# MoE dispatch in the two-layer conv/GLA trunk: key transpose placement, row-index computation, startup semaphores

A Trainium2 kernel in raw Bass, reviewed for correctness before it was run.

## The reference

~~~python
import jax, jax.numpy as jnp
from jax import lax
import numpy as np
D_MODEL = 1024
BATCH = 1
SEQ = 256
DEPTH = 2
CONV_CH = 512
CONV_K = 3
GLA_HEADS = 4
GLA_DK = 64
GLA_DV = 128
GLA_KW = GLA_HEADS * GLA_DK
GLA_VW = GLA_HEADS * GLA_DV
GLA_RANK = 16
GLA_TAU = 16.0
GLA_CHUNK = 64
N_BRANCH = 2
IN_SIZES = (CONV_CH, CONV_CH, CONV_CH, GLA_KW, GLA_KW, GLA_VW, GLA_VW, GLA_RANK, D_MODEL, D_MODEL)
IN_COLS = 3 * CONV_CH + 2 * GLA_KW + 2 * GLA_VW + GLA_RANK + 2 * D_MODEL
D_FF = 2816
N_EXPERTS = 8
TOP_K = 2
D_FF_EXPERT = 3584
N_DENSE = (DEPTH + 1) // 2
N_MOE = DEPTH // 2
EPS = 1e-6
kernel_name = "hybrid_conv_gla_moe_block"
def rmsnorm(x, g):
    xf = x.astype(jnp.float32)
    y = xf * lax.rsqrt(jnp.mean(xf * xf, axis=-1, keepdims=True) + EPS)
    return (y * g.astype(jnp.float32)).astype(x.dtype)
def short_conv(u, w):
    c = u.shape[-1]
    return lax.conv_general_dilated(u, w.astype(u.dtype)[:, None, :], window_strides=(1,),
                                    padding=[(CONV_K - 1, 0)],
                                    dimension_numbers=("NWC", "WIO", "NWC"),
                                    feature_group_count=c)
def gla(q, k, v, log_a):
    bn, t, h, dk = q.shape
    dv = v.shape[-1]
    L = GLA_CHUNK
    n = t // L
    def to_chunks(z):
        return z.astype(jnp.float32).reshape(bn, n, L, h, z.shape[-1]).transpose(1, 0, 3, 2, 4)
    qc, kc, vc, gc = (to_chunks(z) for z in (q * (dk ** -0.5), k, v, log_a))
    causal = jnp.tril(jnp.ones((L, L), dtype=bool))
    def step(S, inp):
        q_, k_, v_, g_ = inp
        b = jnp.cumsum(g_, axis=-2)
        o_inter = jnp.einsum("bhlk,bhkv->bhlv", q_ * jnp.exp(b), S)
        diff = b[:, :, :, None, :] - b[:, :, None, :, :]
        decay = jnp.exp(jnp.where(causal[:, :, None], diff, -jnp.inf))
        scores = jnp.einsum("bhik,bhjk,bhijk->bhij", q_, k_, decay)
        o = o_inter + jnp.einsum("bhij,bhjv->bhiv", scores, v_)
        b_last = b[:, :, -1:, :]
        S = jnp.exp(b_last[:, :, 0, :])[..., None] * S + jnp.einsum(
            "bhjk,bhjv->bhkv", k_ * jnp.exp(b_last - b), v_)
        return S, o
    S0 = jnp.zeros((bn, h, dk, dv), jnp.float32)
    _, o = lax.scan(step, S0, (qc, kc, vc, gc))
    return o.transpose(1, 0, 3, 2, 4).reshape(bn, t, h, dv)
def token_mixer(hn, w_in, w_a2, b_a, conv_w, gla_norm_g, w_branch, w_out):
    bn, t, _ = hn.shape
    p = hn @ w_in
    idx, acc = [], 0
    for s in IN_SIZES[:-1]:
        acc += s
        idx.append(acc)
    xc, gb_c, gc_c, q, k, v, g_out, a_low, gate_a, gate_b = jnp.split(p, idx, axis=-1)
    y_a = gb_c * short_conv(gc_c * xc, conv_w)
    log_a = jax.nn.log_sigmoid((a_low @ w_a2 + b_a).astype(jnp.float32)) / GLA_TAU
    o = gla(q.reshape(bn, t, GLA_HEADS, GLA_DK), k.reshape(bn, t, GLA_HEADS, GLA_DK),
            v.reshape(bn, t, GLA_HEADS, GLA_DV), log_a.reshape(bn, t, GLA_HEADS, GLA_DK))
    o = rmsnorm(o, gla_norm_g).astype(hn.dtype).reshape(bn, t, GLA_VW)
    y_b = o * jax.nn.silu(g_out)
    ya_d = y_a @ w_branch[0]
    yb_d = y_b @ w_branch[1]
    merged = jax.nn.sigmoid(gate_a) * ya_d + jax.nn.sigmoid(gate_b) * yb_d
    return merged @ w_out
def swiglu(h, w_gate, w_up, w_down):
    return (jax.nn.silu(h @ w_gate) * (h @ w_up)) @ w_down
def moe(h, w_router, w_gate, w_up, w_down):
    logits = (h @ w_router).astype(jnp.float32)
    top_l, top_i = lax.top_k(logits, TOP_K)
    top_w = jax.nn.softmax(top_l, axis=-1)
    gates = jnp.sum(jax.nn.one_hot(top_i, N_EXPERTS, dtype=jnp.float32) * top_w[..., None],
                    axis=-2).astype(h.dtype)
    y = jnp.zeros_like(h)
    for e in range(N_EXPERTS):
        y = y + gates[..., e:e + 1] * swiglu(h, w_gate[e], w_up[e], w_down[e])
    return y
def setup_inputs(seed: int = 0) -> dict:
    key = jax.random.key(seed)
    ks = jax.random.split(key, 24)
    f32 = jnp.float32
    def nrm(k, shape, fan_in):
        return jax.random.normal(k, shape, f32) * (fan_in ** -0.5)
    def gain(k, shape):
        return 1.0 + 0.02 * jax.random.normal(k, shape, f32)
    return {
        "x": jax.random.normal(ks[0], (BATCH, SEQ, D_MODEL), f32),
        "ln1_g": gain(ks[1], (DEPTH, D_MODEL)),
        "w_in": nrm(ks[2], (DEPTH, D_MODEL, IN_COLS), D_MODEL),
        "w_a2": nrm(ks[3], (DEPTH, GLA_RANK, GLA_KW), GLA_RANK),
        "b_a": 0.1 * jax.random.normal(ks[4], (DEPTH, GLA_KW), f32),
        "conv_w": nrm(ks[5], (DEPTH, CONV_K, CONV_CH), CONV_K),
        "gla_norm_g": gain(ks[6], (DEPTH, GLA_DV)),
        "w_branch": nrm(ks[7], (DEPTH, N_BRANCH, CONV_CH, D_MODEL), CONV_CH),
        "w_out": nrm(ks[8], (DEPTH, D_MODEL, D_MODEL), D_MODEL),
        "ln2_g": gain(ks[9], (DEPTH, D_MODEL)),
        "ffn_w_gate": nrm(ks[10], (N_DENSE, D_MODEL, D_FF), D_MODEL),
        "ffn_w_up": nrm(ks[11], (N_DENSE, D_MODEL, D_FF), D_MODEL),
        "ffn_w_down": nrm(ks[12], (N_DENSE, D_FF, D_MODEL), D_FF),
        "w_router": nrm(ks[13], (N_MOE, D_MODEL, N_EXPERTS), D_MODEL),
        "moe_w_gate": nrm(ks[14], (N_MOE, N_EXPERTS, D_MODEL, D_FF_EXPERT), D_MODEL),
        "moe_w_up": nrm(ks[15], (N_MOE, N_EXPERTS, D_MODEL, D_FF_EXPERT), D_MODEL),
        "moe_w_down": nrm(ks[16], (N_MOE, N_EXPERTS, D_FF_EXPERT, D_MODEL), D_FF_EXPERT),
        "final_g": gain(ks[17], (D_MODEL,)),
    }
def reference(x, ln1_g, w_in, w_a2, b_a, conv_w, gla_norm_g, w_branch, w_out, ln2_g,
              ffn_w_gate, ffn_w_up, ffn_w_down, w_router, moe_w_gate, moe_w_up, moe_w_down,
              final_g):
    for l in range(DEPTH):
        x = x + token_mixer(rmsnorm(x, ln1_g[l]), w_in[l], w_a2[l], b_a[l], conv_w[l],
                            gla_norm_g[l], w_branch[l], w_out[l])
        h = rmsnorm(x, ln2_g[l])
        j = l // 2
        if l % 2 == 0:
            x = x + swiglu(h, ffn_w_gate[j], ffn_w_up[j], ffn_w_down[j])
        else:
            x = x + moe(h, w_router[j], moe_w_gate[j], moe_w_up[j], moe_w_down[j])
    return rmsnorm(x, final_g)
_drawn_inputs = setup_inputs
def setup_inputs(seed=0):
    import zlib
    import numpy as np
    out = dict(_drawn_inputs(seed))
    spreads = {}
    factors = {}
    for name, (base, spread) in spreads.items():
        noise = np.random.default_rng([zlib.crc32(name.encode()), seed]).standard_normal(out[name].shape)
        drawn = base * np.exp(spread * noise) if base else spread * noise
        out[name] = __import__('jax').numpy.asarray(drawn.astype(out[name].dtype))
    for name, factor in factors.items():
        out[name] = (out[name] * factor).astype(out[name].dtype)
    return out
~~~

## The kernel before

This version failed with a data race:

~~~text
PsumBankConflict: PSUM bank conflict (core 0): DVE READ(bank3) and the earlier PE WRITE(bank3) both use PSUM bank 3, partitions 0-31, and nothing orders them: the earlier instruction is PE instruction #4458 and engine DVE is only synchronized with PE instructions through #4449. Two engines may not access one 2048-byte PSUM bank within the same 32-partition quadrant at the same time, reads included and whether or not their bytes overlap (here partitions 0-31 on PE and 0-13 on DVE): the bank is one single-ported RAM per partition and the hardware does not arbitrate. On trn2 the NEFF runs to completion and NRT reports TRAINIUM_NC_ERROR_TYPE_PSUM_COLLISION (NRT_EXEC_COMPLETED_WITH_ERR, code 1004), a colliding read can return corrupted data and a colliding Activation or DVE write is mostly dropped; measured for every pairing of a PE write, an Activation read or write and a DVE read or write in one block, clean across quadrants and across banks. Order the two with a semaphore wait, or put them on different banks. (neuron-cc's scheduler fences such pairs, in a pass concourse does not run; Tile serializes the accesses to each PSUM bank.)
Prior Instruction I-7453 :  PE Matmult out=[dt.float32@bank3_set:[[512, 32], [1, 256]]] in=[dt.float32@mem_set+20480:[[29192, 128], [128, 8], [1, 32]], dt.float32@mem_set+22016:[[29192, 128], [1, 32]]] start_tensor_calc=True stop_tensor_calc=False tile_size=(128, 32) tile_position=(0, 0) 
[cut]
~~~

Parts that the change does not touch are left out, as marked.

~~~python
from contextlib import ExitStack
import numpy as np
import concourse.bass as bass
from concourse import mybir
F32 = mybir.dt.float32
F32R = mybir.dt.float32r
I32 = mybir.dt.int32
F16 = mybir.dt.float16
ALU = mybir.AluOpType
ACT = mybir.ActivationFunctionType
AX = mybir.AxisListType
P = 128
D = 1024
SEQ = 256
TB = SEQ // P
KT = D // P
DEPTH = 2
CONV = 512
CB = CONV // P
TAPS = 3
HEADS = 4
DK = 64
DV = 128
KW = HEADS * DK
VW = HEADS * DV
HP = HEADS // 2
RANK = 16
TAU = 16.0
L = 64
NCH = SEQ // L
FF = 2816
NE = 8
TOPK = 2
FFE = 3584
EPS = 1e-6
LEVELS = [32, 16, 8, 4, 2, 1]
NL = len(LEVELS)
CHUNK = 2048
PIECE = CHUNK // 2
R = 6
H = 6
C_X, C_GB, C_GC = 0, CONV, 2 * CONV
C_Q = 3 * CONV
C_K = C_Q + KW
C_V = C_K + KW
C_GO = C_V + VW
C_AL = C_GO + VW
C_GA = C_AL + RANK
C_GBR = C_GA + D
WIN = ([("q", C_Q), ("k", C_K), ("v0", C_V), ("v1", C_V + 256), ("xc0", C_X), ("xc1", C_X + 256),
# ... lines 51 to 53 left out
MIX_CHUNKS = 1 + len(WIN) + 4 + 4
MIX_PIECES = 2 * MIX_CHUNKS
UNIT_NAMES = (["alow"] + [w[0] for w in WIN] + [f"ya{n}" for n in range(4)] + [f"yb{n}" for n in range(4)]
              + [f"wo{n}" for n in range(4)])
UNIT = {name: n for n, name in enumerate(UNIT_NAMES)}
UNIT_PIECES = {"alow": 2, **{w[0]: 4 + 2 * n for n, w in enumerate(WIN)}, "ya0": 44, "ya1": 44, "ya2": 46, "ya3": 46,
               "yb0": 48, "yb1": 48, "yb2": 50, "yb3": 50, "wo0": 56, "wo1": 56, "wo2": 58, "wo3": 58}
N_TURNED = 10
STEPS = FF // 256
FFN_PIECES = 6 * STEPS
WIDTH = [1024, 1024, 1024, 512]
OFF = [0, 1024, 2048, 3072]
ESTEPS = len(WIDTH)
LAST = ESTEPS - 1
PART = [w // P for w in WIDTH]
G_AT = [0, 16, 40, 64]
U_AT = [8, 24, 48]
D_AT = [32, 56, 72, 80]
HALF = CHUNK // 2
ITEM_HALVES = 84
RM = 21
W_HALVES = 9
MOE_AT = [R * CHUNK + HALF * p for p in range(W_HALVES)] + [CHUNK + HALF * p for p in range(10)] + [0, HALF]
def loaded(n):
    if G_AT[LAST] <= n < D_AT[LAST - 1]:
        return 2 * (n % 2 == 0)
    return 1
SLOTS = 96
GROUPS = SLOTS // 32
LV = (SEQ - 1) // SLOTS
EXTRA = (SEQ * TOPK) // (SLOTS + 1)
MAX_ITEMS = NE + EXTRA
QUARTERS = 4
QW = D // QUARTERS
MIX_BASE = [0, MIX_PIECES + FFN_PIECES]
FFN_BASE = MIX_PIECES
MOE_BASE = 2 * MIX_PIECES + FFN_PIECES
assert sum(WIDTH) == FFE and ITEM_HALVES % RM == 0 and MOE_BASE // 2 % R == MOE_AT[W_HALVES] // CHUNK
K_ID, K_PW = 0, 128
K_BASE = K_PW + HEADS
K_TRI, K_ONE, K_IOTA, K_RESET = (K_BASE + P * n for n in range(4))
K_LVL = K_RESET + SEQ
K_REV = K_LVL + (NL + 1) * L
K_EID = K_REV + NE
K_END = K_EID + NE
K_ROW = K_END
K_SLOT = K_ROW + SEQ
K_ALL = K_SLOT + GROUPS
def constants():
# ... lines 103 to 116 left out
    c[:, K_ROW:K_ROW + SEQ] = QUARTERS * np.arange(SEQ)[None, :] + a[:, None] // 32
    c[:, K_SLOT:K_SLOT + GROUPS] = 32 * np.arange(GROUPS)[None, :] + a[:, None] % 32 + 1
    return c
def trunk(nc, x_d, ln1_d, w_in_d, w_a2_d, small_d, gla_g_d, w_br_d, w_out_d, ln2_d, fg_d, fu_d, fd_d,
          w_r_d, eg_d, eu_d, ed_d, fin_d, const_d, out_d):
    with ExitStack() as ctx:
        def sb(name, shape, dt=F32):
            return ctx.enter_context(nc.sbuf_tensor(name, shape, dt))
        def sem(name):
            return ctx.enter_context(nc.semaphore(name))
        bank = [ctx.enter_context(nc.psum_tensor(f"bank{n}", [P, 512], F32)) for n in range(8)]
        WORK = 16904
        mem = sb("mem", [P, R * CHUNK + WORK])
        def raw(slot, first=0, size=CHUNK):
            if isinstance(slot, int):
                return mem[:, slot * CHUNK + first:slot * CHUNK + first + size]
            return mem[:, bass.ds(slot * CHUNK + first, size)]
        w_hi = sb("w_hi", [P, H, PIECE], F32R)
        w_lo = sb("w_lo", [P, H, PIECE], F32R)
# ... lines 136 to 147 left out
        KEYS = MAX_ITEMS + 1
        LATE = W_HALVES * HALF + 3 * 768
        KEY_AT = LATE + SEQ // 2
        FETCH_AT = KEY_AT + KEYS * SEQ // 2
        hn_rows = nc.dram_tensor("hn_rows", (SEQ * QUARTERS, QW), F32, kind="Internal").ap()
        key_cols = nc.dram_tensor("key_cols", (KEYS, SEQ), F16, kind="Internal").ap()
# ... lines 154 to 167 left out
        gs = carve(2048, TB, VW)
        qe, ke = carve(3072, NL, SEQ), carve(4608, NL, SEQ)
        yb = carve(3072, TB, VW)
        exd = carve(6144, NL + 1, SEQ)
        kdT, qiT = carve(8192, HP, SEQ), carve(8704, HP, SEQ)
        u = carve(9216, CB, SEQ + 2)
        cv = carve(10248, CB, SEQ)
        kd = carve(9216, TB, HP, P)
        st = carve(9728, NCH - 1, HP, DV)
        sc = carve(10496, TB, HEADS, L)
        bb, zz, la = carve(11272, HP, SEQ), carve(11784, HP, SEQ), carve(12296, HP, SEQ)
        eb = la
        al = carve(10248, SEQ)
        KEPT = WORK - 4096
        assert KEPT >= max(R * CHUNK, 12808)
        hn = carve(KEPT, TB, D)
        gate = carve(KEPT, 2, KT, SEQ)
        sg = carve(KEPT + 2048, 512)
        hf = carve(KEPT + 2560, 2, 512)
        rt = carve(KEPT + 3584, 512)
        lt = hf[0:NE, 0, 0:SEQ]
        ex = carve(W_HALVES * HALF, GROUPS, KT, 32)
        eh = [carve(W_HALVES * HALF + 768 * n, 768) for n in (1, 2)]
        key_line = carve(LATE, SEQ // 2)[0:KEYS, :].bitcast(F16)
        key_rows = carve(KEY_AT, KEYS * SEQ // 2).bitcast(F16).rearrange("p (i t) -> p i t", i=KEYS)
        fetched = carve(FETCH_AT, GROUPS * QW)
        slot_const = carve(FETCH_AT + GROUPS * QW, SEQ + GROUPS)
        row_of, slot_of = slot_const[:, 0:SEQ], slot_const[:, SEQ:SEQ + GROUPS]
        assert FETCH_AT + GROUPS * QW + SEQ + GROUPS <= KEPT + 2048
        row_sum, row_f = rt[:, 0:SEQ], rt[:, SEQ:SEQ + GROUPS]
        row_i = rt[:, SEQ + GROUPS:SEQ + 2 * GROUPS].bitcast(I32)
        msg = carve(KEPT + 2048, 768)
        mhf = carve(KEPT + 2816, 768)
        def mixed(n, h):
            return bank[n][:, :].rearrange("p (g h n) -> p g h n", g=2, h=2)[:, :, h, :]
        def moe_half(n, size=1):
            at = MOE_AT[n % RM]
            return mem[:, at:at + size * HALF]
        small = sb("small", [P, DEPTH, CB * TAPS + HP])
        wa2 = sb("wa2", [RANK, DEPTH, KW])
        glag = sb("glag", [P, DEPTH, DV])
        ss = sb("ss", [P, 2 * TB])
        ms = sb("ms", [P, TB])
        rs = sb("rs", [P, TB])
        oss = sb("oss", [P, TB, HEADS])
        ors = sb("ors", [P, TB, HEADS])
        keys = sb("keys", [P, TB, MAX_ITEMS + 1])
        gates = sb("gates", [P, TB, MAX_ITEMS + 1])
        items = sb("items", [P, 1 + MAX_ITEMS], I32)
        ident = const[:, K_ID:K_ID + P]
        ones = const[:, K_ONE:K_ONE + P]
        params_in = sem("params_in")
        base_in, mix_in = sem("base_in"), sem("mix_in")
        x_in = [sem("x_in0"), sem("x_in1")]
        gain_in = sem("gain_in")
        raw_in = [sem(f"raw_in{n}") for n in range(R)]
        moe_in = [sem(f"moe_in{n}") for n in range(RM)]
        half_used = sem("half_used")
        hi_done, lo_done, piece_used = sem("hi_done"), sem("lo_done"), sem("piece_used")
        turned = sem("turned")
# ... lines 228 to 251 left out
        perm_done, gather_full, ex_done, pt_done = (sem(n) for n in (
            "perm_done", "gather_full", "ex_done", "pt_done"))
        keys_turned, keys_copied = sem("keys_turned"), sem("keys_copied")
        hn_out, keys_out, keys_in, rows_sum, rows_done, fetch_in = (sem(n) for n in (
            "hn_out", "keys_out", "keys_in", "rows_sum", "rows_done", "fetch_in"))
        esg_done, ehf_done, eh_done = (sem(n) for n in ("esg_done", "ehf_done", "eh_done"))
        ey_h, ey_l, scat_full, scat_done = (sem(n) for n in (
            "ey_h", "ey_l", "scat_full", "scat_done"))
        stored = sem("stored")
        def turns(ap, parts=2):
# ... lines 262 to 281 left out
        NORM_TURNED = [N_TURNED * (n // 2) + 6 * (n % 2) for n in range(4)]
        block = ctx.enter_context(nc.Block())
        @block.sync
        def _(sp):
# ... lines 286 to 345 left out
            def load_item(e, free):
# ... lines 347 to 352 left out
                for s in range(LAST):
                    cols = slice(OFF[s], OFF[s] + WIDTH[s])
                    for w, first in ((eg_d, G_AT[s]), (eu_d, U_AT[s])):
                        for k in range(KT):
                            put(first + k, kn(w, k, 1, cols))
                    if s:
                        for n in range(PART[s - 1]):
                            put(D_AT[s - 1] + n, kn(ed_d, OFF[s - 1] // P + n, 1, slice(0, D)))
                for k in range(0, KT, 2):
                    n = G_AT[LAST] + k
                    free(n + 1)
                    for h, w in enumerate((eg_d, eu_d)):
# ... lines 365 to 369 left out
            def free_first(n):
# ... lines 371 to 374 left out
                else:
                    sp.wait_ge(half_used, n - RM + 2)
            load_item(0, free_first)
            with sp.Fori(1, NE) as i:
                load_item(i, lambda n: sp.wait_ge(half_used, ITEM_HALVES * i + n - RM + 2))
            load_gain(4, fin_d)
            sp.wait_ge(routed, 1)
            n_items = sp.value_load(items[0:1, 0:1], min_val=NE, max_val=MAX_ITEMS)
            with sp.If(n_items > NE):
                with sp.Fori(NE, n_items) as i:
                    e = sp.value_load(items[0:1, bass.ds(i + 1, 1)], min_val=0, max_val=NE - 1)
                    load_item(e, lambda n: sp.wait_ge(half_used, ITEM_HALVES * i + n - RM + 2))
            for n in range(2 * TB):
                t, cols = n // 2, slice(512 * (n % 2), 512 * (n % 2) + 512)
# ... lines 389 to 392 left out
        def _(act):
# ... lines 394 to 417 left out
            def norm_squares(n, parts, done=0):
                for p in parts:
# ... lines 420 to 426 left out
                    nc.scalar.activation(hn[:, p // 2, cols], x[:, p // 2, cols], ACT.Square,
                                         accum_out=ss[:, p:p + 1]).then_inc(sq_done, 1)
            def norm_transposed(n, parts):
                for m in parts:
# ... lines 431 to 433 left out
            for l in range(DEPTH):
# ... lines 435 to 486 left out
                for t in range(TB):
                    act.wait_ge(o_full, TB * l + t + 1)
                    for h in range(HEADS):
                        ins = nc.scalar.activation(yb[:, t, h * DV:(h + 1) * DV], bank[6 + t][:, h * DV:(h + 1) * DV],
                                                   ACT.Square, accum_out=oss[:, t, h:h + 1])
                    ins.then_inc(o_sq, 1)
                after(21)
# ... lines 494 to 509 left out
                if l == 0:
# ... lines 511 to 519 left out
                    with act.Fori(0, (STEPS - 1) // 2) as r:
                        for s in range(2):
                            first = q0 + 4 + 6 * s
                            def loop_split(lo, hi, first=first):
                                for n in range(lo, hi):
                                    q = first + H + n
                                    split(q, turn=16 * r + 16 * (q // 2 // R + 1), used=12 * r + q - H + 1)
                            loop_split(0, 2)
                            act.wait_ge(piece_used, 12 * r + first + 2)
                            nc.scalar.activation(sg[:, :], bank[0][:, :], ACT.Silu).then_inc(sg_done, 1)
                            loop_split(2, 4)
# ... lines 531 to 536 left out
            act.wait_ge(dif_done, 1)
            nc.scalar.activation(rt[:, 64:66], rt[:, 66:68], ACT.Exp).then_inc(pex_done, 1)
            def output_split(used):
                act.wait_ge(half_used, used)
                nc.scalar.copy(ys_hi[:, 0:512], bank[4][:, :]).then_inc(ey_h, 1)
                nc.scalar.copy(ys_hi[:, 512:768], bank[5][:, 0:256]).then_inc(ey_h, 1)
            act.wait_ge(routed, 1)
            n_items = act.value_load(items[0:1, 0:1], min_val=NE, max_val=MAX_ITEMS)
            with act.Fori(0, n_items) as i:
                def gate_silu(s):
                    act.wait_ge(half_used, ITEM_HALVES * i + G_AT[s] + 8 + 1)
                    if s:
                        act.wait_ge(ehf_done, 2 * ESTEPS * i + 2 * s)
# ... lines 550 to 563 left out
        def _(dve):
# ... lines 565 to 640 left out
            for l in range(DEPTH):
# ... lines 642 to 703 left out
                def scores(batch):
                    h, first = batch // 2, 4 * (batch % 2)
                    if batch == 0:
                        step(nc.vector.memset(sc[:, :, :, :], 0.0))
                    dve.wait_ge(sc_full, 4 * l + batch + 1)
                    for m in range(first, min(first + 4, NL + 1)):
                        mask = const[:, K_LVL + m * L:K_LVL + (m + 1) * L].bitcast(I32)
                        at = (m - first) * TB * L
                        for a in range(2):
                            if m == NL:
# ... lines 714 to 841 left out
            def r2(at):
                return rt[:, at:at + TB]
            def r8(at):
                return rt[:, at:at + TB * NE].rearrange("p (b e) -> p b e", b=TB)
            lg, one1, one2, tmp = r8(0), r8(16), r8(32), r8(48)
            m1, m2, k1, pex, dif, p1, p2 = r2(68), r2(70), r2(72), r2(64), r2(66), r2(74), r2(76)
            mask, over, run, cnt = r8(80), rt[:, 96:112], rt[:, 112:128], rt[:, 128:136]
            sel = rt[:, 136:136 + EXTRA * LV * NE].rearrange("p (n e) -> p n e", n=EXTRA)
            fitems = rt[:, 216:216 + 1 + MAX_ITEMS]
            deep = rt[:, 232:232 + EXTRA]
            prod = rt[:, 240:240 + 3 * EXTRA * LV * NE].rearrange("p (m n e) -> p m n e", m=3, n=EXTRA)
            rev = const[:, K_REV:K_REV + NE]
            dve.wait_ge(lg_full, 1)
# ... lines 855 to 858 left out
            def pick(logits, best, one):
                step(nc.vector.tensor_reduce(best, logits, AX.X, ALU.max))
                for t in range(TB):
                    ins = nc.vector.scalar_tensor_tensor(out=tmp[:, t, :], in0=logits[:, t, :], scalar=best[:, t:t + 1],
                                                         in1=rev, op0=ALU.is_equal, op1=ALU.mult)
                step(ins)
                step(nc.vector.tensor_reduce(k1, tmp, AX.X, ALU.max))
                for t in range(TB):
                    ins = nc.vector.tensor_scalar(one[:, t, :], rev, k1[:, t:t + 1], None, ALU.is_equal)
                step(ins)
            pick(lg, m1, one1)
# ... lines 870 to 879 left out
            for t in range(TB):
                ins = nc.vector.tensor_scalar(perm[:, t, :], const[:, K_IOTA:K_IOTA + SLOTS], keys[:, t, 0:1], None,
                                              ALU.is_equal)
            ins.then_inc(perm_done, 1)
            for v in range(LV):
# ... lines 885 to 889 left out
            for n in range(EXTRA):
                ins = nc.vector.scalar_tensor_tensor(out=sel[:, n, :], in0=run, scalar=float(n + 1), in1=over,
                                                     op0=ALU.is_equal, op1=ALU.mult)
            step(ins)
            step(nc.vector.tensor_reduce(deep, sel[:, :, NE:LV * NE], AX.X, ALU.add))
            def picked(pairs):
                for n, (src, _) in enumerate(pairs):
                    ins = nc.vector.tensor_tensor(prod[:, n, :, :].rearrange("p n (v e) -> p (n v) e", e=NE),
                                                  sel.rearrange("p n (v e) -> p (n v) e", e=NE),
                                                  src.unsqueeze(1).to_broadcast([P, EXTRA * LV, NE]), ALU.mult)
                step(ins)
                for n, (_, dst) in enumerate(pairs):
                    ins = nc.vector.tensor_reduce(dst, prod[:, n, :, :], AX.X, ALU.add)
                step(ins)
            picked([(keys[:, t, 0:NE], keys[:, t, NE:NE + EXTRA]) for t in range(TB)]
                   + [(const[:, K_EID:K_EID + NE], fitems[:, 1 + NE:1 + NE + EXTRA])])
            for t in range(TB):
                ins = nc.vector.scalar_tensor_tensor(out=keys[:, t, NE:NE + EXTRA], in0=deep, scalar=-float(SLOTS),
                                                     in1=keys[:, t, NE:NE + EXTRA], op0=ALU.mult, op1=ALU.add)
            step(ins)
            step(nc.vector.tensor_scalar(keys[:, :, NE:NE + EXTRA], keys[:, :, NE:NE + EXTRA], -float(SLOTS), None, ALU.add))
            nc.vector.tensor_copy(items[:, :], fitems).then_inc(routed, 1)
            ex_flat = ex.rearrange("p g k s -> p (g k s)")
            def slot_rows(i):
                def keys_of(j):
                    return key_rows[:, bass.ds(j, 1), :].rearrange("p m t -> p (m t)")
                dve.wait_ge(keys_in, 32)
                for g in range(GROUPS):
                    ins = nc.vector.tensor_scalar(perm_t[:, g * SEQ:(g + 1) * SEQ], keys_of(i), slot_of[:, g:g + 1], None,
                                                  ALU.is_equal)
                ins.then_inc(pt_done, 1)
                for g in range(GROUPS):
                    ins = nc.vector.scalar_tensor_tensor(out=row_sum, in0=keys_of(i + 1), scalar=slot_of[:, g:g + 1],
                                                         in1=row_of, op0=ALU.is_equal, op1=ALU.mult,
                                                         accum_out=row_f[:, g:g + 1])
                    step(ins)
                nc.vector.tensor_copy(row_i, row_f).then_inc(rows_done, 1)
            def fetched_turn(i):
                dve.wait_ge(fetch_in, 16 * GROUPS * i)
                nc.vector.transpose(ex_flat, fetched).then_inc(ex_done, 1)
            def output_split(count):
                dve.wait_ge(ey_h, count + 1)
                nc.vector.tensor_tensor(ys_lo[:, 0:512], bank[4][:, :], ys_hi[:, 0:512].bitcast(F32), ALU.subtract)
                dve.wait_ge(ey_h, count + 2)
                nc.vector.tensor_tensor(ys_lo[:, 512:768], bank[5][:, 0:256], ys_hi[:, 512:768].bitcast(F32), ALU.subtract
                                        ).then_inc(ey_l, 1)
            def residual(n, count, i):
                t, half = n // 2, n % 2
                dve.wait_ge(scat_full, count + 1)
                for q in (2 * half, 2 * half + 1):
                    cols = slice(256 * q, 256 * q + 256)
                    ins = nc.vector.scalar_tensor_tensor(out=x[:, t, cols], in0=bank[4 + q][:, 256 * t:256 * t + 256], scalar=gates[:, t, i],
                                                         in1=x[:, t, cols], op0=ALU.mult, op1=ALU.add)
                ins.then_inc(scat_done, 1)
            dve.wait_ge(gather_full, 1)
            nc.vector.transpose(ex_flat[:, 0:512], bank[0][:, :])
            dve.wait_ge(gather_full, 2)
            nc.vector.transpose(ex_flat[:, 512:768], bank[1][:, 0:256]).then_inc(ex_done, 1)
            dve.wait_ge(pex_done, 1)
            step(nc.vector.tensor_scalar(p1, pex, 1.0, None, ALU.add))
            step(nc.vector.reciprocal(p1, p1))
            step(nc.vector.tensor_tensor(p2, pex, p1, ALU.mult))
            for t in range(TB):
                ins = nc.vector.tensor_scalar(gates[:, t, 1:1 + NE], one1[:, t, :], p1[:, t:t + 1], None, ALU.mult)
            step(ins)
# ... lines 955 to 959 left out
            dve.wait_ge(keys_turned, 1)
            nc.vector.tensor_copy(key_line, bank[3][0:KEYS, SEQ:2 * SEQ]).then_inc(keys_copied, 1)
            dve.wait_ge(routed, 1)
            n_items = dve.value_load(items[0:1, 0:1], min_val=NE, max_val=MAX_ITEMS)
            with dve.Fori(0, n_items) as i:
                def hidden(s):
                    used, silu = (U_AT[s] if s < LAST else G_AT[s]) + 8, 2 * ESTEPS * i + 2 * s
                    dve.wait_ge(half_used, ITEM_HALVES * i + used + 1)
                    two, one = WIDTH[s] // 2, WIDTH[s] // 4
                    dve.wait_ge(esg_done, silu + 1)
# ... lines 970 to 998 left out
        def _(pool):
            chain = [0]
            def step(ins):
                chain[0] += 1
                ins.then_inc(pool_step, 1)
                pool.wait_ge(pool_step, chain[0])
            def root(n):
                for t in range(TB):
                    pool.wait_ge(ms_done, 2 * n + t + 1)
                    nc.gpsimd.tensor_tensor(rs[:, t:t + 1], ms[:, t:t + 1], const[:, K_PW:K_PW + 1], ALU.pow
                                            ).then_inc(rs_done, 1)
            pool.wait_ge(base_in, 16)
            for l in range(DEPTH):
                root(2 * l)
                for h in range(HP):
                    pool.wait_ge(b_done, l + 1)
                    b_h = bb[:, h, :]
                    for n, m in enumerate(LEVELS):
# ... lines 1017 to 1022 left out
                    nc.gpsimd.tensor_tensor(exd[:, NL, :].rearrange("p (c m) -> p c m", m=L),
                                            blk[:, :, L - 1:L].to_broadcast([P, NCH, L]), blk, ALU.subtract
                                            ).then_inc(expo_done, 1)
                    pool.wait_ge(exp_done, HP * l + h + 1)
                    if h == 0:
                        pool.wait_ge(q_done, l + 1)
                        pool.wait_ge(k_done, l + 1)
                        if l:
                            pool.wait_ge(o_full, TB * l)
                    nc.gpsimd.tensor_tensor(kdT[:, h, :], kT[:, h, :], exd[:, NL, :], ALU.mult).then_inc(kd_made, 1)
                    if h == 0:
                        pool.wait_ge(eb_done, l + 1)
                        nc.gpsimd.tensor_tensor(qiT[:, :, :], qT[:, :, :], eb[:, :, :], ALU.mult).then_inc(qi_done, 1)
                    if h:
                        pool.wait_ge(sc_full, 4 * l + 2)
                    for n in range(NL):
                        nc.gpsimd.tensor_tensor(later(qe[:, n, :], LEVELS[n]), later(qT[:, h, :], LEVELS[n]),
                                                later(exd[:, n, :], LEVELS[n]), ALU.mult)
                        ins = nc.gpsimd.tensor_tensor(ke[:, n, :], kT[:, h, :], exd[:, n, :], ALU.mult)
                    ins.then_inc(qk_done, 1)
                    pool.wait_ge(qk_done, HP * l + h + 1)
                pool.wait_ge(silu_done, 2 * l + 2)
                if l == 0:
                    pool.wait_ge(params_in, 48)
                for t in range(TB):
                    g4 = gs[:, t, :].rearrange("p (h n) -> p h n", h=HEADS)
                    ins = nc.gpsimd.tensor_tensor(g4, g4, glag[:, l, :].unsqueeze(1).to_broadcast([P, HEADS, DV]), ALU.mult)
                ins.then_inc(gs_done, 1)
                for t in range(TB):
                    pool.wait_ge(oms_done, TB * l + t + 1)
                    nc.gpsimd.tensor_tensor(ors[:, t, :], oss[:, t, :], const[:, K_PW:K_PW + HEADS], ALU.pow
                                            ).then_inc(ors_done, 1)
                root(2 * l + 1)
            pool.wait_ge(hn_done, 4 * 4)
            nc.gpsimd.dma_start(hn_rows.rearrange("(t p q) n -> p t (q n)", p=P, q=QUARTERS), hn[:, :, :]
                                ).then_inc(hn_out, 16)
            pool.wait_ge(routed, 1)
            n_items = pool.value_load(items[0:1, 0:1], min_val=NE, max_val=MAX_ITEMS)
            pool.wait_ge(hn_out, 16)
            pool.wait_ge(keys_copied, 1)
            nc.gpsimd.dma_start(key_cols[:, :], key_line).then_inc(keys_out, 16)
            pool.wait_ge(keys_out, 16)
            nc.gpsimd.dma_start(key_rows.rearrange("p i t -> p (i t)"),
                                key_cols.rearrange("i t -> (i t)").partition_broadcast(P)).then_inc(keys_in, 16)
            nc.gpsimd.dma_start(slot_const, const_d[:, K_ROW:K_ALL]).then_inc(keys_in, 16)
            with pool.Fori(1, n_items) as i:
                pool.wait_ge(rows_done, i)
                for g in range(GROUPS):
                    nc.gpsimd.indirect_dma_start(fetched[:, g * QW:(g + 1) * QW], None, hn_rows[:, :],
                                                 bass.IndirectOffsetOnAxis(ap=row_i[:, g:g + 1], axis=0)
                                                 ).then_inc(fetch_in, 16)
            root(2 * DEPTH)
        @block.tensor
        def _(pe):
            def mm(out, lhs, rhs, first=False, last=False):
                return nc.tensor.matmul(out, lhs, rhs, start=first, stop=last, skip_group_check=True)
            def mm3(out, sta, mov, first=False, last=False):
                mm(out, sta[0], mov[0], first)
                mm(out, sta[0], mov[1])
                return mm(out, sta[1], mov[0], False, last)
            def piece(q, done=None):
                pe.wait_ge(lo_done, q + 1 if done is None else done)
                return w_hi[:, q % H, :], w_lo[:, q % H, :]
            def pair(p, f):
                return f(p[0]), f(p[1])
            def claim(l, name):
                n = UNIT[name]
                if n >= 4:
                    pe.wait_ge(*unit_read(l, UNIT_NAMES[n - 4]))
                else:
                    pe.wait_ge(tl_done, 8 * l + n + 1)
                return bank[n % 4]
            def norm_transposed(n):
                for t in range(TB):
                    for m in range(4):
                        if m % 2 == 0:
                            pe.wait_ge(hn_done, 4 * n + 2 * t + m // 2 + 1)
# ... lines 1100 to 1135 left out
            for l in range(DEPTH):
# ... lines 1137 to 1157 left out
                def scores(batch):
                    h, first = batch // 2, 4 * (batch % 2)
                    if batch == 0:
                        pe.wait_ge(z_read, l + 1)
                    if 4 * l + batch:
                        pe.wait_ge(sc_done, 4 * l + batch)
                    pe.wait_ge(qk_done, HP * l + h + 1)
                    for m in range(first, min(first + 4, NL + 1)):
                        for c in range(NCH):
                            for a in range(2):
# ... lines 1168 to 1171 left out
                                else:
                                    lhs, rhs, width = kT[rows, h, cols], qT[rows, h, cols], L
                                at = (m - first) * TB * L + c // 2 * width
                                ins = nc.tensor.matmul(bank[4 + a][(c % 2) * L:(c % 2 + 1) * L, at:at + width], lhs, rhs,
                                                       start=True, stop=True)
# ... lines 1177 to 1220 left out
                for a in range(2):
# ... lines 1222 to 1232 left out
                    if a == 0:
                        ins.then_inc(o_part, 1)
                def branch(q0, y, first, names, l=l):
                    outs = [claim(l, name) for name in names]
                    for half in range(2):
                        w = pair(piece(q0 + half), lambda a: a.rearrange("p (k n) -> p k n", k=2))
                        for k in range(2):
                            kk = 2 * half + k
                            if first is not None and k == 0:
                                pe.wait_ge(yt_l, first + half + 1)
                            for b in range(4):
                                ins = mm3(outs[b // 2][:, b % 2 * SEQ:(b % 2 + 1) * SEQ],
# ... lines 1245 to 1347 left out
            pe.wait_ge(mask_done, 1)
            masks = rt[:, 80:96].rearrange("p (b e) -> p b e", b=TB)
            tri = const[:, K_TRI:K_TRI + P]
            nc.tensor.matmul(bank[5][:, 0:NE], tri, masks[:, 0, :], start=True, stop=True)
# ... lines 1352 to 1356 left out
            def strided(w, q):
                return w.rearrange("p (j q r) -> p j q r", q=4, r=32)[:, :, q, :]
            def gather():
                for g in range(GROUPS):
                    cols = slice(g % 2 * 256, (g % 2 + 1) * 256)
                    for t in range(TB):
                        for q in range(4):
                            ins = mm(bank[g // 2][32 * q:32 * q + 32, cols],
                                     perm[:, t, 32 * g:32 * g + 32].bitcast(F32), hn[:, t, q * QW:(q + 1) * QW],
                                     t == 0 and g % 2 == 0, t == TB - 1)
                    if g:
                        ins.then_inc(gather_full, 1)
            def scatter(ys_count):
                pe.wait_ge(ey_l, ys_count)
                pe.wait_ge(pt_done, ys_count - 1)
                for t in range(TB):
                    for ys in (ys_hi, ys_lo):
                        for g in range(GROUPS):
                            at = (g * TB + t) * P
                            for q in range(4):
                                rows = slice(32 * q, 32 * q + 32)
                                ins = mm(bank[4 + q][:, 256 * t:256 * t + 256], perm_t[rows, at:at + P],
                                         ys[rows, 256 * g:256 * g + 256],
                                         t == 0 and ys is ys_hi and g == 0, ys is ys_lo and g == GROUPS - 1)
                ins.then_inc(scat_full, 1)
            pe.wait_ge(rank_full, 1)
            pe.wait_ge(rank_read, 1)
            for n in range(4, 8):
                ins = mm(bank[n][:, :], zeros[:, :], zeros[:, 0:1].to_broadcast([P, 512]), True, True)
            ins.then_inc(half_used, 1)
            pe.wait_ge(perm_done, 1)
            gather()
            def half(i, n):
                loads = [m for m in range(ITEM_HALVES) if m % RM == n % RM for _ in range(loaded(m))]
                if loaded(n):
                    count = sum(m <= n for m in loads)
                    pe.wait_ge(moe_in[n % RM], 16 * len(loads) * i + 16 * count)
                return moe_half(n)
            def wide_unit(i, banks, at, ks):
                for kk in ks:
                    w = half(i, at + kk)
                    for g in range(GROUPS):
                        cols = slice(g % 2 * 256, (g % 2 + 1) * 256)
                        for q in range(4):
                            ins = mm(banks[g // 2][32 * q:32 * q + 32, cols], ex[:, g, kk, :],
                                     strided(w, q), kk == 0 and g % 2 == 0, kk == KT - 1)
                    ins.then_inc(half_used, 1)
            def expert_down(i, s, blocks):
                for n in blocks:
                    w = half(i, D_AT[s] + n)
                    first, last = s == 0 and n == 0, s == LAST and n == PART[s] - 1
                    for g in range(GROUPS):
                        at = 32 * (g * PART[s] + n)
                        cols = slice(g % 2 * 256, (g % 2 + 1) * 256)
                        for q in range(4):
                            ins = mm(bank[4 + g // 2][32 * q:32 * q + 32, cols], eh[s % 2][:, at:at + 32],
                                     w[:, q * 256:(q + 1) * 256], first and g % 2 == 0, last)
                    ins.then_inc(half_used, 1)
            gate_banks, up_banks = (bank[0], bank[1]), (bank[2], bank[3])
            def item(i, lead, first=False):
                pe.wait_ge(ex_done, i + 1)
                if not first:
                    pe.wait_ge(ehf_done, 2 * ESTEPS * i)
                wide_unit(i, gate_banks, G_AT[0], range(8))
                if first:
                    pe.wait_ge(routed, 1)
                    for t in range(TB):
                        ins = nc.tensor.transpose(bank[3][0:KEYS, SEQ + t * P:SEQ + (t + 1) * P], keys[:, t, :], ident)
                    ins.then_inc(keys_turned, 1)
                wide_unit(i, up_banks, U_AT[0], range(4))
                if lead:
                    scatter(i + 1)
                wide_unit(i, up_banks, U_AT[0], range(4, 8))
                pe.wait_ge(scat_done, 4 * i + 4)
                for s in range(1, LAST):
                    pe.wait_ge(esg_done, 2 * ESTEPS * i + 2 * s)
                    wide_unit(i, gate_banks, G_AT[s], range(8))
                    pe.wait_ge(ehf_done, 2 * ESTEPS * i + 2 * s)
                    wide_unit(i, up_banks, U_AT[s], range(8))
                    pe.wait_ge(eh_done, ESTEPS * i + s)
                    expert_down(i, s - 1, range(8))
                pe.wait_ge(esg_done, 2 * ESTEPS * i + 2 * LAST)
                wide_unit(i, gate_banks, G_AT[LAST], range(8))
                pe.wait_ge(eh_done, ESTEPS * i + LAST)
                expert_down(i, LAST - 1, range(8))
                pe.wait_ge(eh_done, ESTEPS * i + ESTEPS)
                expert_down(i, LAST, range(4))
            for i in range(NE):
                item(i, i > 0, i == 0)
            pe.wait_ge(routed, 1)
            n_items = pe.value_load(items[0:1, 0:1], min_val=NE, max_val=MAX_ITEMS)
            scatter(NE + 1)
            with pe.If(n_items > NE):
                with pe.Fori(NE, n_items) as i:
                    item(i, False)
                    scatter(i + 2)
def kernel(**inputs):
    import concourse.bacc as _bacc
    from concourse.bass_utils import run_bass_kernel_spmd as _run
# ... lines 1456 to 1467 left out
    args = [nc.dram_tensor(name, value.shape, F32, kind="ExternalInput").ap() for name, value in arrays.items()]
    args.append(nc.dram_tensor("out_0_dram", (1, SEQ, D), F32, kind="ExternalOutput").ap())
# ... lines 1470 to 1473 left out
~~~

## The change

The change removes the bank 3 conflict between the key-row copy and the first up-projection. The key transposes move between the two halves of the gate projection, and the tensor engine waits for `keys_copied` before it writes the up banks. The row lookup inside the runtime loop gets its own semaphore with a trip-dependent target and a separate fp16 scratch row per slot group. The startup zeroing of banks 4–7 now signals `half_used` after bank 5 and `scat_full` after bank 7, so the first residual round has its own signal.

~~~diff
--- before.py
+++ after.py
@@ -193,10 +193,11 @@
         fetched = carve(FETCH_AT, GROUPS * QW)
         slot_const = carve(FETCH_AT + GROUPS * QW, SEQ + GROUPS)
         row_of, slot_of = slot_const[:, 0:SEQ], slot_const[:, SEQ:SEQ + GROUPS]
         assert FETCH_AT + GROUPS * QW + SEQ + GROUPS <= KEPT + 2048
-        row_sum, row_f = rt[:, 0:SEQ], rt[:, SEQ:SEQ + GROUPS]
-        row_i = rt[:, SEQ + GROUPS:SEQ + 2 * GROUPS].bitcast(I32)
+        row_sum = rt[:, 0:GROUPS * SEQ // 2].bitcast(F16).rearrange("p (g t) -> p g t", g=GROUPS)
+        row_f, row_i = rt[:, 384:384 + GROUPS], rt[:, 388:388 + GROUPS].bitcast(I32)
+        assert GROUPS * SEQ // 2 <= 384
         msg = carve(KEPT + 2048, 768)
         mhf = carve(KEPT + 2816, 768)
         def mixed(n, h):
             return bank[n][:, :].rearrange("p (g h n) -> p g h n", g=2, h=2)[:, :, h, :]
@@ -918,12 +919,12 @@
                     ins = nc.vector.tensor_scalar(perm_t[:, g * SEQ:(g + 1) * SEQ], keys_of(i), slot_of[:, g:g + 1], None,
                                                   ALU.is_equal)
                 ins.then_inc(pt_done, 1)
                 for g in range(GROUPS):
-                    ins = nc.vector.scalar_tensor_tensor(out=row_sum, in0=keys_of(i + 1), scalar=slot_of[:, g:g + 1],
-                                                         in1=row_of, op0=ALU.is_equal, op1=ALU.mult,
-                                                         accum_out=row_f[:, g:g + 1])
-                    step(ins)
+                    nc.vector.scalar_tensor_tensor(out=row_sum[:, g, :], in0=keys_of(i + 1), scalar=slot_of[:, g:g + 1],
+                                                   in1=row_of, op0=ALU.is_equal, op1=ALU.mult,
+                                                   accum_out=row_f[:, g:g + 1]).then_inc(rows_sum, 1)
+                dve.wait_ge(rows_sum, GROUPS * i + GROUPS)
                 nc.vector.tensor_copy(row_i, row_f).then_inc(rows_done, 1)
             def fetched_turn(i):
                 dve.wait_ge(fetch_in, 16 * GROUPS * i)
                 nc.vector.transpose(ex_flat, fetched).then_inc(ex_done, 1)
@@ -1066,8 +1067,9 @@
                                 key_cols.rearrange("i t -> (i t)").partition_broadcast(P)).then_inc(keys_in, 16)
             nc.gpsimd.dma_start(slot_const, const_d[:, K_ROW:K_ALL]).then_inc(keys_in, 16)
             with pool.Fori(1, n_items) as i:
                 pool.wait_ge(rows_done, i)
+                pool.wait_ge(hn_out, 16)
                 for g in range(GROUPS):
                     nc.gpsimd.indirect_dma_start(fetched[:, g * QW:(g + 1) * QW], None, hn_rows[:, :],
                                                  bass.IndirectOffsetOnAxis(ap=row_i[:, g:g + 1], axis=0)
                                                  ).then_inc(fetch_in, 16)
@@ -1382,9 +1384,11 @@
             pe.wait_ge(rank_full, 1)
             pe.wait_ge(rank_read, 1)
             for n in range(4, 8):
                 ins = mm(bank[n][:, :], zeros[:, :], zeros[:, 0:1].to_broadcast([P, 512]), True, True)
-            ins.then_inc(half_used, 1)
+                if n == 5:
+                    ins.then_inc(half_used, 1)
+            ins.then_inc(scat_full, 1)
             pe.wait_ge(perm_done, 1)
             gather()
             def half(i, n):
                 loads = [m for m in range(ITEM_HALVES) if m % RM == n % RM for _ in range(loaded(m))]
@@ -1416,14 +1420,17 @@
             def item(i, lead, first=False):
                 pe.wait_ge(ex_done, i + 1)
                 if not first:
                     pe.wait_ge(ehf_done, 2 * ESTEPS * i)
-                wide_unit(i, gate_banks, G_AT[0], range(8))
+                wide_unit(i, gate_banks, G_AT[0], range(4))
                 if first:
                     pe.wait_ge(routed, 1)
                     for t in range(TB):
                         ins = nc.tensor.transpose(bank[3][0:KEYS, SEQ + t * P:SEQ + (t + 1) * P], keys[:, t, :], ident)
                     ins.then_inc(keys_turned, 1)
+                wide_unit(i, gate_banks, G_AT[0], range(4, 8))
+                if first:
+                    pe.wait_ge(keys_copied, 1)
                 wide_unit(i, up_banks, U_AT[0], range(4))
                 if lead:
                     scatter(i + 1)
                 wide_unit(i, up_banks, U_AT[0], range(4, 8))
~~~

## The check

The check is the build for the chip, then a run in the instruction-level simulator with its race detector on. The run must end, and the outputs must be finite and agree with the reference within bounds. The ways it can end:

A. it passes
B. a data race: two accesses to the same memory (SBUF, PSUM or DRAM) that nothing orders, a PSUM bank conflict among them
C. a semaphore race: a wait that different increments can meet, or an increment or clear that is not ordered with a wait and can change what the wait sees
D. deadlock or hang: instructions wait on each other for ever, whether the build finds the cycle, the simulator stops, or the run times out
E. NaN or inf turns up in an output or on the way
F. wrong values: finite, but they differ from the reference by more than the check allows
G. a read of memory that was never written or still holds another tile's data, or an access out of bounds
H. the build refuses the kernel: no space, an operand or instruction that the hardware rules do not allow, or a check of the builder such as low-precision accumulation
I. the chip stops the program with an error

## The review, before the run

**Bank 3, the earlier failure.** PE writes the two key transposes and DVE reads `bank[3][0:KEYS, SEQ:2 * SEQ]`. PE then runs gate halves 4–7, which touch only banks 0 and 1. `pe.wait_ge(keys_copied, 1)` stands before the first up matmul, so the reported pair is ordered.

This adds no cycle. Before the copy, DVE waits on `gather_full`, `pex_done` and `keys_turned`. The old run reached this read synchronized with PE only through #4449, the second transpose, so the hidden lines before it need nothing later from PE. `routed` precedes DVE's `gather_full` wait and is already met.

**`half_used`.** It still receives exactly one startup increment. After eight gate halves it is 9, which matches `ITEM_HALVES * i + G_AT[s] + 8 + 1`. SP's `n - RM + 2` is unchanged. The increment now covers banks 4 and 5 only, which are the banks `output_split` reads.

**`scat_full`.** Increments are 1 at startup, 7 from items 1–7, 1 from `scatter(NE + 1)`, and one per extra item. The total is `n_items + 1`.

Item 0 has no scatter, yet PE waits `scat_done` at `4 * i + 4` = 4. DVE must therefore finish a residual round over the zeroed banks. `residual` waits `count + 1`; with `count = i`, trip 0 needs 1 and the last round needs `n_items + 1`, which match. The calls are not shown. If they pass `i - 1`, trip 1 would run one scatter early. The edit makes sense only with `i`.

**Banks 4–7 afterwards.** Scatter waits `ey_l`, so the ACT and DVE reads of banks 4 and 5 are done. Banks 6 and 7 are covered by the earlier `scat_done`. Down projections start after `scat_done >= 4i + 4`. Scatter's row tile q writes only bank `4 + q`, so row tiles never share a bank.

**Row lookup.** The old `step` compares against a Python counter fixed at trace time, which is wrong inside `dve.Fori`. The new wait `GROUPS * i + GROUPS` matches three increments per trip. Each group has its own `row_sum[:, g, :]`, so there is no unordered overwrite within a trip.

`row_sum` fills `rt` columns 0–383, `row_f` 384–386 and `row_i` 388–390, all inside 512. `prod` reaches column 479 but is finished by then. Values are at most 1023 with one match per slot, so fp16 is exact, and `accum_out` stays fp32. The builder accepting an fp16 output beside an fp32 accumulator is likely.

**`row_i` and `fetched`.** Pool reads `row_i` after `rows_done >= i`. DVE's fetch wait of 48 per trip comes before the next overwrite if `fetched_turn` precedes the next `slot_rows`. The extra `hn_out` wait is harmless.

**Aliasing.** `key_rows` (work columns 11648–13440), `fetched` (to 14208) and `slot_const` (to 14467) overlap `hn` (12808–14856). Pool first waits `hn_out` and then `keys_copied`, which follows PE's gather through `keys_turned`. All of these loads are therefore ordered after the readers of `hn`.

**Layout.** A row index is `4 * token + quarter`, which agrees with the `hn_rows` rearrange. The 32×32 transpose gives the same `ex` layout as the initial gather. Empty slots fetch row 0 and are dropped by zero columns of `perm_t`.

**Last trip.** `keys_of(i + 1)` reaches index 13 at most, and `KEYS` is 14. Pool fetches only `n_items - 1` times, so the hidden DVE loop must skip the last `fetched_turn`.

**Least trusted.** The unseen DVE loop body: the order of `residual` before `slot_rows` (reuse of `perm_t`), the guard on the last `fetched_turn`, and the zero in gate column 0. The fetch path did not run to completion in the earlier failure. Nothing visible contradicts it.

A 54%, B 14%, C 4%, D 12%, E 3%, F 6%, G 3%, H 4%, I 0%.

Forecast: A.

## The result

The version passed the check.

## Why

**Bank 3.** The earlier run failed with a DVE read of bank 3, partitions 0-13, against PE instruction #4458. DVE was synchronized with PE only through #4449.

`KEYS` is 14, so the read is the `key_line` copy. If #4449 is the second key transpose, the next eight matmuls are groups 0 and 1 of the first up half, and #4458 is group 2, tile 0. The printed operands agree: `mem_set+20480` is half 8, or `U_AT[0]`, and `mem_set+22016` is `ex` at group 2.

The new line `pe.wait_ge(keys_copied, 1)` now stands before that unit. Between the transposes and this wait PE runs gate halves 4 to 7, which write banks 0 and 1 only. Moving the transposes without adding the wait would have left the pair unordered.

The wait closes no cycle. In PE order the transposes and `keys_turned` come before the wait on `keys_copied`. In DVE order `keys_turned` comes before the copy, and the earlier run reached that read knowing PE only through #4449.

**Startup signals.** `half_used` still gets one startup increment, now on bank 5. Eight gate halves bring it to 9, which is `ITEM_HALVES * i + G_AT[s] + 8 + 1` for trip 0, step 0. Banks 4 and 5 are the ones `output_split` reads. `residual` reads banks 4 to 7, and the new `scat_full` increment is on bank 7.

The `scat_full` increments total 1 at startup, 7 from items 1 to 7, 1 from `scatter(NE + 1)`, and one per extra item: `n_items + 1`. With `count = i`, trip 0 of `residual` needs 1 and the final round needs `n_items + 1`.

Without the startup increment this count would stall (not run). In PE order, item 0 waits `scat_done` at 4, and the first scatter comes later, in item 1. DVE's trip 0 would wait for that scatter, and PE would wait for DVE. The `residual` calls are left out above, so `count = i` is inferred; a call with `i - 1` would let this wait pass one scatter early.

**Row lookup.** `rows_sum` gets three increments per trip, and `GROUPS * i + GROUPS` follows the trip number. The three products land in separate rows `row_sum[:, g, :]`, so they need no wait between them.

The product rows fill `rt` columns 0 to 383. Left at column 256, `row_f` would lie inside group 2's row. It now sits at 384, `row_i` at 388, and an assert guards the boundary. Row numbers reach 4 × 255 + 3 = 1023, which fp16 holds exactly, and the accumulator output remains fp32.

**Reuse of `hn`.** `key_rows`, `fetched` and `slot_const` overlap `hn`. Pool waits `hn_out` and then `keys_copied` before loading them. `keys_copied` follows `keys_turned`, which PE raises after its gather has read `hn`.

**What stays open.** No run leaves out one edit alone. The earlier run proves only the bank 3 fault; the need for the other edits rests on counting. DVE's `step` is left out above, so a trace-time counter in it is an inference from Pool's `step`. Why the loop repeats `pool.wait_ge(hn_out, 16)`, when Pool has already waited on it, is not settled. Nor is it shown whether the checked inputs entered the branch `n_items > NE`.

## On a chip

The PSUM page of the Trainium skill says the hardware does not arbitrate a shared bank and quadrant and reports a collision as status 1004, so the bank 3 order matters there too; in the code it rests on a semaphore, not on timing. The code takes its trip count from `items`, so one simulated input set leaves other routings open, possibly extra items among them. No chip run is shown.

## The review in hindsight

The forecast was right. The deciding step was placing `pe.wait_ge(keys_copied, 1)` before the first up matmul, then using the earlier report's #4449 to show that DVE reaches the copy without needing anything later from PE. That closed both the race and the possible deadlock.

The `scat_full` count was also done with real totals, and the unseen `residual` argument was marked as a condition. It could have gone one step further: with `count = i`, the version before had nothing to start trip 0, which explains why the startup increment belongs to the change.

Two statements were loose. "The old `step` compares against a Python counter fixed at trace time" was put as fact, though only Pool's `step` is printed. The words "dropped by zero columns of `perm_t`" should say zero rows: slots lie on partitions, and tokens run along the columns. Neither affects the outcome.

## What to carry to other kernels

When a small result is parked in a PSUM bank that a later accumulation will use, look for a wait on the reader's completion before the first matmul into that bank, even if the columns differ. Then check that the reader needs nothing the writer does after that wait. When a startup increment is moved or split, list the banks each waiter reads and recount every increment from startup to the last trip.
